# A change to a kernel

A Trainium2 kernel in Tile for eight cores. Each change is traced through the code before it is run; then its result is given, and at the end why.

## The inputs

From the reference program:

~~~python
D_MODEL = 1024
BATCH = 1
SEQ = 256
DEPTH = 2
ATTN_HEAD_DIM = 64
ATTN_HEADS = D_MODEL // 256
ATTN_V_DIM = 2 * ATTN_HEAD_DIM
ATTN_QK_WIDTH = ATTN_HEADS * 2 * ATTN_HEAD_DIM
ATTN_V_WIDTH = ATTN_HEADS * ATTN_V_DIM
Q_BLOCK = 128
ROPE_THETA = 10000.0
SSM_GROUP_CH = 16
SSM_GROUPS = D_MODEL // 32
SSM_WIDTH = SSM_GROUPS * SSM_GROUP_CH
SSM_STATE = 64
SSM_DT_MIN = 1e-3
SSM_DT_MAX = 1e-1
N_BRANCHES = 2
OFF_K = ATTN_QK_WIDTH
OFF_V = OFF_K + ATTN_QK_WIDTH
OFF_U = OFF_V + ATTN_V_WIDTH
OFF_G = OFF_U + SSM_WIDTH
IN_WIDTH = OFF_G + N_BRANCHES * D_MODEL
D_FF = 256 * ((8 * D_MODEL // 3 + 255) // 256)
N_EXPERTS = 8
TOP_K = 2
MOE_BLOCK = 256
RMS_EPS = 1e-6
kernel_name = "hybrid_diffattn_s5_moe_encoder"
~~~

The reference program's inputs, by name, type and shape, before any split over the cores:

~~~text
x: bfloat16 [1, 256, 1024]
norm_mix: bfloat16 [2, 1024]
w_in: bfloat16 [2, 1024, 4096]
attn_lambda: bfloat16 [2, 4, 64]
attn_subln: bfloat16 [2, 128]
ssm_lam_re: bfloat16 [2, 2, 32, 64]
ssm_lam_im: bfloat16 [2, 2, 32, 64]
ssm_log_dt: bfloat16 [2, 2, 32]
ssm_b_re: bfloat16 [2, 2, 32, 64, 16]
ssm_b_im: bfloat16 [2, 2, 32, 64, 16]
ssm_c_re: bfloat16 [2, 2, 32, 16, 64]
ssm_c_im: bfloat16 [2, 2, 32, 16, 64]
ssm_d: bfloat16 [2, 512]
w_glu: bfloat16 [2, 512, 512]
w_branch: bfloat16 [2, 2, 512, 1024]
w_out: bfloat16 [2, 1024, 1024]
norm_ffn: bfloat16 [2, 1024]
ffn_w1: bfloat16 [1, 1024, 2816]
ffn_w3: bfloat16 [1, 1024, 2816]
ffn_w2: bfloat16 [1, 2816, 1024]
moe_router: bfloat16 [1, 1024, 8]
moe_w1: bfloat16 [1, 8, 1024, 2816]
moe_w3: bfloat16 [1, 8, 1024, 2816]
moe_w2: bfloat16 [1, 8, 2816, 1024]
norm_final: bfloat16 [1024]
~~~

## The kernel

This version passes the check below. Parts that the changes do not touch are left out, as marked.

~~~python
import math
from collections import deque
from contextlib import ExitStack
import numpy as np
import ml_dtypes
import concourse.bass as bass
import concourse.tile as tile
from concourse import mybir
BF = mybir.dt.bfloat16
F32 = mybir.dt.float32
ALU = mybir.AluOpType
ACTF = mybir.ActivationFunctionType
AX = mybir.AxisListType
NK = 73
TWO_PI = 6.283185
MAGIC = 12582912.0
EPS = 1e-6
def input_shard_spec():
    ab = ("core_a", "core_b", "hbm")
    return {
        "x": (None, ab, None),
        "ssm_lam_re": (None, None, ab, None),
# ... lines 23 to 45 left out
        for pair in range(2):
# ... lines 47 to 67 left out
def kernel(tc, ins, outs):
    nc = tc.nc
    V, A, G, S, P = nc.vector, nc.scalar, nc.gpsimd, nc.sync, nc.tensor
# ... lines 71 to 74 left out
    RG = [list(range(8))]
    W0, W1, W2, W3 = 2, 3, 6, 8
    with ExitStack() as st:
# ... lines 78 to 86 left out
        def mmps(shape, dt=F32, name="mm"):
            return ps.tile(shape, dt, name=name, tag="mm")
        xb = wk.tile([128, 256], BF, name="xb")
        S.dma_start(out=xb[:], in_=ins["x"].rearrange("o j (fq f) -> (o j fq) f", fq=4))
        cf = cst.tile([128, cf_np.shape[1]], F32, name="cf")
        cb = cst.tile([128, 384], BF, name="cb")
        A.preload_act_table(ACTF.Exp)
        onesf = wk.tile([128, 128], F32, name="onesf")
        V.memset(onesf[:], 1.0)
        neghalf = cst.tile([128, 1], F32, name="neghalf")
        V.memset(neghalf[:], -0.5)
        wd = cst.tile([128, 512], BF, name="wd")
# ... lines 99 to 104 left out
        econ = cst.tile([128, 1], F32, name="econ")
        G.memset(econ[:], math.e)
        def gain(src, name, eng=S):
            t = cst.tile([128, 256], BF, name=name)
            ap = src.rearrange("(fq f) -> fq f", fq=4)
            apb = bass.AP(ap.tensor, ap.offset, [[0, 32], [256, 4], [1, 256]])
            return t, (lambda: eng.dma_start(out=t[:], in_=apb))
# ... lines 112 to 114 left out
        dm = pd.tile([128, 512], F32, name="dm")
        def warm(n_):
            for i_ in range(n_):
                P.matmul(dm[:], wd[:, 0:128], wd[:], start=True, stop=True)
        def smps(shape, dt=F32, name="sm"):
            return pq.tile(shape, dt, name=name, tag="sm")
        raw = []
        def load_raw(l, go, go2):
            pr = wk.tile([8, 128], BF, name=f"pr{l}")
            ld = wk.tile([4, 2], BF, name=f"ld{l}")
            dd = wk.tile([2, 32], BF, name=f"dd{l}")
            bt = wk.tile([128, 2, 4, 16], BF, name=f"bt{l}")
            ct = wk.tile([64, 2, 128], BF, name=f"ct{l}")
            raw.append((pr, ld, dd, bt, ct))
            go(S.dma_start, out=pr[0:4, :], in_=ins["ssm_lam_re"][l].rearrange("d (pair g) p -> (d pair) (g p)", g=2))
            go(S.dma_start, out=pr[4:8, :], in_=ins["ssm_lam_im"][l].rearrange("d (pair g) p -> (d pair) (g p)", g=2))
            go(S.dma_start, out=ld[:], in_=ins["ssm_log_dt"][l].rearrange("d (pair g) -> (d pair) g", g=2))
            E = A if l == 0 else S
            for ri, ncn in enumerate(("ssm_c_re", "ssm_c_im")):
                cs = ins[ncn][l].rearrange("d (pair g) h p -> g (d pair) h p", g=2)
                for g in range(2):
                    go2(E.dma_start, out=ct[:, ri, 64 * g:64 * g + 64], in_=cs[g])
            for ri, nb in enumerate(("ssm_b_re", "ssm_b_im")):
                go2(S.dma_start, out=bt[:, ri], in_=ins[nb][l].rearrange("d (pair g) p h -> (g p) (d pair) h", g=2))
            go2(E.dma_start, out=dd[:], in_=ins["ssm_d"][l].rearrange("(pair c) -> pair c", pair=2))
            go2(E.dma_start, out=lamt[l][:], in_=ins["attn_lambda"][l].partition_broadcast(128))
            if l == 0:
                go2(E.dma_start, out=subln[:], in_=ins["attn_subln"].rearrange("l e -> e l"), allow_slow_non_contiguous=True)
        lamt = [cst.tile([128, 4, 64], BF, name=f"lamt{l}") for l in range(2)]
        subln = cst.tile([128, 2], BF, name="subln")
        raw_late = []
        load_raw(0, lambda f, **k: f(**k), lambda f, **k: raw_late.append((f, k)))
        xn_r = [exb.tile([128, 8, 256], BF, name=f"xn_r{i}") for i in range(2)]
        rs_r = [exb.tile([128, 8, 256], BF, name=f"rs_r{i}") for i in range(2)]
        a_r = [exb.tile([128, 8, 128], BF, name="a_r")] * 2
        s_r = [exb.tile([128, 4, 256], BF, name="s_r")] * 2
        h_r = xn_r[1][:].rearrange("p a f -> p (a f)")
        g_r = exb.tile([128, 2], F32, name="g_r")
# ... lines 153 to 158 left out
        def exchange(dst, src, dst_tile, **pat):
            sem = sems.pop(0)
            inc = cc.remote_dma_broadcast_einops(dst, src, remote_sem=sem, **pat)
            return lambda: cc.wait_inc(sem, inc, acquire=[dst_tile[:]])
# ... lines 163 to 165 left out
        SYNC = mybir.DependencyInfo(mybir.DependencyClass.Sync, mybir.DependencyReason.DATA)
        pending = deque()
        def release(n, marker):
            for _ in range(n):
                if pending:
                    d = pending.popleft()()
                    tc.add_manual_dep(d.ins, marker.ins.name, SYNC, reason="load window")
        def defer(fn, *a, **k):
            pending.append(lambda: fn(*a, **k))
        NC1, NC2 = 256, 256 + 4 * NK + 128
        xcur = wk.tile([128, 256], F32, name="x0", tag="xcur", bufs=2)
# ... lines 177 to 179 left out
        identf, iota = cf[:, 128:256], cf[:, NC2:NC2 + 256]
        identb, tri, ones = cb[:, 0:128], cb[:, 128:256], cb[:, 256:384]
        def load_win(l, go):
            w = ovl.tile([128, 8, 704], BF, name=f"win{l}", offset=0)
            src = ins["w_in"][l].rearrange("(k p) c -> p k c", p=128)
            go[0](S.dma_start, out=w[:, :, 0:64], in_=src[:, :, bass.ds(1536 + pid * 64, 64)])
            go[1](S.dma_start, out=w[:, :, 64:192], in_=src[:, :, bass.ds(512 + head * 128, 128)])
            go[2](S.dma_start, out=w[:, :, 192:320], in_=src[:, :, bass.ds(1024 + head * 128, 128)])
            go[3](S.dma_start, out=w[:, :, 320:448], in_=src[:, :, bass.ds(head * 128, 128)])
            go[4](S.dma_start, out=w[:, :, 448:576], in_=src[:, :, bass.ds(2048 + pid * 128, 128)])
            go[5](S.dma_start, out=w[:, :, 576:704], in_=src[:, :, bass.ds(3072 + pid * 128, 128)])
            return w
        def now(f, **k):
            f(**k)
        win = [load_win(0, [now, defer, defer, defer, defer, defer]), None]
        rk = cst.tile([128, 2, 128], F32, name="ropek")
        defer(S.dma_start, out=rk[:], in_=rope_d[0:256, :].rearrange("(t p) c -> p t c", p=128))
        rq = cst.tile([128, 128], F32, name="ropeq")
        defer(S.dma_start, out=rq[:], in_=rope_d[bass.ds(half * 128 + 256, 128), :])
        def load_mix(l, go):
            def T(shape, name, o):
                return ovl.tile(shape, BF, name=f"{name}{l}", offset=11264 + o)
            wg = T([128, 4, 512], "wg", 0)
            wb0 = T([128, 4, 128], "wb0", 4096)
            wb1 = T([128, 4, 128], "wb1", 5120)
            wo = T([128, 1024], "wo", 6144)
            wgp = ovl.tile([128, 4, 4, 128], BF, name=f"wgp{l}", offset=36864)
            g4 = ins["w_glu"][l].rearrange("(R k x) n -> k R x n", k=4, x=16)
            b4 = ins["w_branch"][l, 1].rearrange("(R k x) n -> k R x n", k=4, x=16)
            for k in range(4):
                go(S.dma_start, out=wg[:, k], in_=g4[k])
            for k in range(4):
                go(S.dma_start, out=wb1[:, k], in_=b4[k])
            go(S.dma_start, out=wb0[:], in_=ins["w_branch"][l, 0].rearrange("(h e) n -> e h n", e=128))
            go(S.dma_start, out=wo[:], in_=ins["w_out"][l])
            def perm():
                for k in range(4):
                    G.tensor_copy(out=wgp[:, :, k].rearrange("p a (R x) -> p a R x", x=16),
                                  in_=wg[:].rearrange("p a (R k x) -> p a k R x", k=4, x=16)[:, :, k])
            return wgp, wb0, wb1, wo, perm
        mixw = [load_mix(0, defer), None]
        wr = cst.tile([128, 8, 8], F32, name="wr")
        wrb = wk.tile([128, 8, 8], BF, name="wrb")
        f1 = ovl.tile([128, 8, 352], BF, name="f1", offset=19456)
        f3 = ovl.tile([128, 8, 352], BF, name="f3", offset=19456 + 5632)
        f2 = ovl.tile([128, 3, 1024], BF, name="f2", offset=19456 + 11264)
        load_raw(1, defer, defer)
        for i, (nm, l) in enumerate((("norm_ffn", 0), ("norm_mix", 1))):
            t_, ld_ = gain(ins[nm][l], f"g{nm}{l}")
            (g_ffn if i == 0 else g_mix)[l] = t_
            pending.append(ld_)
        defer(S.dma_start, out=f1[:], in_=ins["ffn_w1"][0].rearrange("(k p) f -> p k f", p=128))
        defer(S.dma_start, out=f3[:], in_=ins["ffn_w3"][0].rearrange("(k p) f -> p k f", p=128))
        defer(S.dma_start, out=f2[:, 0:2], in_=ins["ffn_w2"][0, 0:256].rearrange("(k p) d -> p k d", p=128))
        defer(S.dma_start, out=f2[0:96, 2], in_=ins["ffn_w2"][0, 256:352])
        defer(S.dma_start, out=cf[:, NC2:], in_=cf_d[:, NC2:])
        defer(S.dma_start, out=cb[:, 128:384], in_=cb_d[:, 128:384])
        defer(S.dma_start, out=wrb[:], in_=ins["moe_router"][0].rearrange("(k p) e -> p k e", p=128))
        g_ffn[1], ld_ = gain(ins["norm_ffn"][1], "gffn1")
        pending.append(ld_)
        g_fin, ld_ = gain(ins["norm_final"], "gfin")
        pending.append(ld_)
        WINDOWS = dict(mixA0=31, mixB0=4, rs0=2, ag1=8, rs1=5, mixA1=11, mixB1=3, rs2=3)
        def insert(at, fn):
            tail = [pending.popleft() for _ in range(at)]
            rest = list(pending)
            pending.clear()
            pending.extend(tail)
            r = fn()
            pending.extend(rest)
            return r
        m1 = big.tile([128, 11, 8, 256], BF, name="m1", offset=0)
        m3a = big.tile([128, 5, 8, 256], BF, name="m3a", offset=45056)
        m3b = None
        mview = [ins[nm][0, 0].rearrange("(k p) (j c) -> j p k c", p=128, c=256) for nm in ("moe_w1", "moe_w3")]
        def load_m(i, j):
            t = m1[:, j] if i == 0 else (m3a[:, j] if j < 5 else m3b[:, j - 5])
            return S.dma_start(out=t, in_=mview[i][j])
        for j in range(11):
            defer(load_m, 0, j)
            defer(load_m, 1, j)
        def rstd_of(ssum_ps, n, name):
            ms = wk.tile([128, 1], F32, name="ms" + name, tag="ms", bufs=2)
            V.tensor_scalar(out=ms[:], in0=ssum_ps, scalar1=1.0 / n, scalar2=EPS, op0=ALU.mult, op1=ALU.add)
            r = wk.tile([128, 1], F32, name="rs" + name, tag="rstd", bufs=2)
            G.tensor_tensor(out=r[:], in0=ms[:], in1=neghalf[:], op=ALU.pow)
            return r
        def norm_rstd(x, name, hook=lambda i: None, w0=W0, w1=W1):
            sq = wk.tile([128, 256], F32, name="sq" + name, tag="sq", bufs=1)
            ss = wk.tile([128, 1], F32, name="ss" + name, tag="ss", bufs=2)
            A.activation(out=sq[:], in_=x[:], func=ACTF.Square, accum_out=ss[:])
            hook(0)
            warm(w0)
            pt = smps([128, 1], name="pt" + name)
            P.matmul(pt[:], blk, ss[:], start=True, stop=True)
            r = rstd_of(pt[:], 1024.0, name)
            hook(1)
            warm(w1)
            return r
        def norm_ag(x, g, dst, name, hook=lambda i: None, w0=W0, w1=W1):
            r = norm_rstd(x, name, hook, w0, w1)
            xn = wk.tile([128, 256], BF, name="xn" + name, tag="xn", bufs=2)
            V.scalar_tensor_tensor(out=xn[:], in0=x[:], scalar=r[:], in1=g[:], op0=ALU.mult, op1=ALU.mult)
            hook(2)
            pt = smps([128, 2, 32, 4], BF, name="tp" + name)
            for dd in range(2):
                P.transpose(pt[:, dd].rearrange("p j q -> p (j q)"), xn[:, dd * 128:(dd + 1) * 128], identb)
            pay = wk.tile([128, 4, 2, 32], BF, name="pay" + name, tag="pay", bufs=2)
            mk_ = V.tensor_copy(out=pay[:], in_=pt[:].rearrange("p d j q -> p q d j"))
            warm(W2)
            exchange(dst[:], pay[:].rearrange("p a b c -> p (a b c)"), dst, repeat="R p f -> S p R f")()
            return mk_
        def rs_send(psums, scale, dst, name, scale_ap=None):
            part = wk.tile([128, 2, 4, 256], BF, name="part" + name, tag="part")
            for t in range(2):
                for n in range(2):
                    o = part[:, t, 2 * n:2 * n + 2].rearrange("p a b -> p (a b)")
                    sc = scale if scale_ap is None else scale_ap[:, t:t + 1]
                    if n == 0:
                        A.activation(out=o, in_=psums[t][n], func=ACTF.Copy, scale=sc)
                    else:
                        mk_ = V.tensor_scalar(out=o, in0=psums[t][n], scalar1=sc, scalar2=None, op0=ALU.mult)
            exchange(dst[:], part[:].rearrange("p t q f -> p (t q) f"), dst,
                     rearrange="R (S q) tf f -> S (q tf) R f", sizes=dict(q=16))()
            return mk_
        def rs_pre(x, name):
            acc = smps([128, 256], name="acc" + name)
            P.matmul(acc[:], identf, x[:], start=True, stop=False)
            return acc
        def rs_recv(acc, src, name):
            for r in range(8):
                P.matmul(acc[:], identb, src[:, r], start=False, stop=(r == 7))
            xn = wk.tile([128, 256], F32, name="x" + name, tag="xcur", bufs=2)
            V.tensor_copy(out=xn[:], in_=acc[:])
            return xn, acc
        mxst = ExitStack()
        wx = mxst.enter_context(tc.sbuf_pool(name="wx", bufs=1))
        smz = wx.tile([128, 2, 4, 4, 32], BF, name="smz")
        V.memset(smz[:], 0.0)
        caz = ovl.tile([128, 2, 4, 8, 32], BF, name="caz", offset=40960)
        V.memset(caz[:], 0.0)
        zw = cst.tile([128, 128], BF, name="zw")
        V.memset(zw[:], 0.0)
        def bc(ap, shape):
            return ap.broadcast_to(shape)
        lams = [None, None]
        def pexp(o, i, shape):
            G.tensor_tensor(out=o, in0=econ[:].broadcast_to(shape) if len(shape) == 2 else econ[:].unsqueeze(2).broadcast_to(shape), in1=i, op=ALU.pow)
        def lam_prep(l):
            lam_init = 0.8 - 0.6 * math.exp(-0.3 * l)
            t = wx.tile([128, 2, 64], F32, name=f"lamp{l}", tag="lamp")
            V.tensor_tensor(out=t[:], in0=lamt[l][:, 0:4:2], in1=lamt[l][:, 1:4:2], op=ALU.mult)
            r = wx.tile([128, 2], F32, name=f"lamr{l}", tag="lamr")
            V.reduce_sum(out=r[:], in_=t[:], axis=AX.X)
            e = wx.tile([128, 2], F32, name=f"lame{l}", tag="lame")
            pexp(e[:], r[:], [128, 2])
            nl = cst.tile([128, 1], F32, name=f"nlam{l}")
            V.tensor_tensor(out=nl[:], in0=e[:, 1:2], in1=e[:, 0:1], op=ALU.subtract)
            V.tensor_scalar(out=nl[:], in0=nl[:], scalar1=-lam_init, scalar2=None, op0=ALU.add)
            lams[l] = nl
        def s5_prep(l, out, wp):
            pr, ld, dd, bt, ct = raw[l]
            n = f"s5_{l}_"
            ldx = wp.tile([4, 2, 64], BF, name=n + "ldx")
            V.tensor_copy(out=ldx[:], in_=bc(ld[:].unsqueeze(2), [4, 2, 64]))
            tp = smps([128, 16], BF, name=n + "tp")
            P.transpose(tp[:, 0:8], pr[:], identb[0:8, 0:8])
            P.transpose(tp[:, 8:12], ldx[:].rearrange("p g q -> p (g q)"), identb[0:4, 0:4])
            par = wp.tile([128, 12], F32, name=n + "par")
            V.tensor_copy(out=par[:], in_=tp[:, 0:12])
            lre, lim, ldt = par[:, 0:4], par[:, 4:8], par[:, 8:12]
            dt = wp.tile([128, 4], F32, name=n + "dt")
            A.activation(out=dt[:], in_=ldt, func=ACTF.Exp)
            yield
            nn = wp.tile([128, 4], F32, name=n + "nn")
            n2 = wp.tile([128, 4], F32, name=n + "n2")
            V.tensor_tensor(out=nn[:], in0=lre, in1=lre, op=ALU.mult)
            V.tensor_tensor(out=n2[:], in0=lim, in1=lim, op=ALU.mult)
            V.tensor_tensor(out=nn[:], in0=nn[:], in1=n2[:], op=ALU.add)
            V.reciprocal(out=nn[:], in_=nn[:])
            rt = wp.tile([128, 2, 4], F32, name=n + "rt")
            V.tensor_tensor(out=rt[:, 0], in0=lre, in1=dt[:], op=ALU.mult)
            V.scalar_tensor_tensor(out=rt[:, 1], in0=lim, scalar=1.0 / (2 * math.pi), in1=dt[:], op0=ALU.mult, op1=ALU.mult)
            mg = wp.tile([128, 4, 9], F32, name=n + "mg")
            V.tensor_tensor(out=mg[:], in0=bc(rt[:, 0].unsqueeze(2), [128, 4, 9]), in1=mult[:, :, 0:9], op=ALU.mult)
            mge = wp.tile([128, 4, 9], F32, name=n + "mge")
            A.activation(out=mge[:], in_=mg[:], func=ACTF.Exp)
            if l == 0:
                A.preload_act_table(ACTF.Sin)
            ua = wp.tile([128, 2, 4, NK], F32, name=n + "ua")
            ua_at = wp.last
            V.tensor_tensor(out=ua[:, 1], in0=bc(rt[:, 1].unsqueeze(2), [128, 4, NK]), in1=mult, op=ALU.mult)
            rr = wp.tile([128, 2, 4, NK], F32, name=n + "rr")
            yield
            V.tensor_scalar(out=ua[:, 0], in0=ua[:, 1], scalar1=0.25, scalar2=None, op0=ALU.add)
            V.tensor_scalar(out=rr[:], in0=ua[:], scalar1=MAGIC, scalar2=-MAGIC, op0=ALU.add, op1=ALU.add)
            yield
            V.tensor_tensor(out=rr[:, :, :, 0:9], in0=ua[:, :, :, 0:9], in1=rr[:, :, :, 0:9], op=ALU.subtract)
            trigs = wp.tile([128, 2, 4, 9], F32, name=n + "trig")
            A.activation(out=trigs[:], in_=rr[:, :, :, 0:9], func=ACTF.Sin, scale=TWO_PI)
            V.tensor_tensor(out=rr[:, :, :, 9:73], in0=ua[:, :, :, 9:73], in1=rr[:, :, :, 9:73], op=ALU.subtract)
            trigb = wx.tile([128, 2, 4, 64], BF, name=n + "trigb", tag="trigb")
            A.activation(out=trigb[:], in_=rr[:, :, :, 9:73], func=ACTF.Sin, scale=TWO_PI)
            A.preload_act_table(ACTF.Silu if l else ACTF.Exp)
            lrn = wp.tile([128, 2, 4], F32, name=n + "lrn")
            V.tensor_tensor(out=lrn[:, 0], in0=lre, in1=nn[:], op=ALU.mult)
            V.tensor_tensor(out=lrn[:, 1], in0=lim, in1=nn[:], op=ALU.mult)
            yield
            pw = wp.tile([128, 2, 4, 9], F32, name=n + "pw")
            for ri in range(2):
                V.tensor_tensor(out=pw[:, ri], in0=mge[:], in1=trigs[:, ri], op=ALU.mult)
            cps = smps([128, 2, 64], BF, name=n + "cps")
            for ri in range(2):
                P.transpose(cps[:, ri], ct[:, ri], identb[0:64, 0:64])
            cT = wp.tile([128, 2, 4, 16], F32, name=n + "cT")
            cv = cps[:].rearrange("p r (c h) -> p r c h", h=16)
            A.activation(out=cT[:], in_=cv, func=ACTF.Copy)
            dx = wp.tile([2, 4, 32], BF, name=n + "dx")
            V.tensor_copy(out=dx[:], in_=bc(dd[:].unsqueeze(1), [2, 4, 32]))
            tpd = smps([128, 2], BF, name=n + "tpd")
            P.transpose(tpd[:], dx[:].rearrange("p g q -> p (g q)"), identb[0:2, 0:2])
            dcol = wp.tile([128, 2], F32, name=n + "dcol")
            V.tensor_copy(out=dcol[:], in_=tpd[:])
            m2 = wp.tile([128, 4, 4, 8, 16], F32, name=n + "m2")
            def prod(eng, o, a, pwv, k0, nk):
                eng.tensor_tensor(out=o, in0=bc(a.unsqueeze(2), [128, 4, nk, 16]),
                                  in1=bc(pwv[:, :, k0:k0 + nk].unsqueeze(3), [128, 4, nk, 16]), op=ALU.mult)
            prod(G, m2[:, 0], cT[:, 0], pw[:, 0], 0, 8)
            prod(G, m2[:, 1], cT[:, 1], pw[:, 1], 0, 8)
            prod(G, m2[:, 2], cT[:, 0], pw[:, 1], 0, 8)
            prod(G, m2[:, 3], cT[:, 1], pw[:, 0], 0, 8)
            arm = wp.tile([128, 4], F32, name=n + "arm")
            V.tensor_scalar(out=arm[:], in0=pw[:, 0, :, 8], scalar1=-1.0, scalar2=None, op0=ALU.add)
            ai = pw[:, 1, :, 8]
            ww = wp.tile([128, 2, 4], F32, name=n + "ww")
            t1 = wp.tile([128, 4, 4], F32, name=n + "t1")
# ... lines 416 to 418 left out
            V.tensor_tensor(out=t1[:, 3], in0=arm[:], in1=lrn[:, 1], op=ALU.mult)
            V.tensor_tensor(out=ww[:, 0], in0=t1[:, 0], in1=t1[:, 1], op=ALU.add)
            V.tensor_tensor(out=ww[:, 1], in0=t1[:, 2], in1=t1[:, 3], op=ALU.subtract)
            yield
            wq = wp.tile([128, 2, 4, 4], F32, name=n + "wq")
            q = wp.tile([128, 4, 4, 4], F32, name=n + "q")
# ... lines 425 to 428 left out
            V.tensor_tensor(out=q[:, 3], in0=wib_, in1=pw[:, 0, :, 0:4], op=ALU.mult)
            V.tensor_tensor(out=wq[:, 0], in0=q[:, 0], in1=q[:, 1], op=ALU.subtract)
            V.tensor_tensor(out=wq[:, 1], in0=q[:, 2], in1=q[:, 3], op=ALU.add)
            yield
            m = wp.tile([128, 4, 4, 4, 16], F32, name=n + "m", at=ua_at)
            smc = wp.tile([128, 2, 4, 4, 16], BF, name=n + "smc")
            prod(V, m[:, 0], bt[:, 0], wq[:, 0], 0, 4)
            prod(V, m[:, 1], bt[:, 1], wq[:, 1], 0, 4)
            yield
            V.tensor_tensor(out=smc[:, 0], in0=m[:, 0], in1=m[:, 1], op=ALU.subtract)
            prod(V, m[:, 2], bt[:, 0], wq[:, 1], 0, 4)
            yield
            prod(V, m[:, 3], bt[:, 1], wq[:, 0], 0, 4)
            V.tensor_tensor(out=smc[:, 1], in0=m[:, 2], in1=m[:, 3], op=ALU.add)
            yield
            sm = smz
            for ri in range(2):
                for g in range(2):
                    hp = slice(64 * g, 64 * g + 64)
                    A.activation(out=sm[hp, ri, :, :, 16 * g:16 * g + 16], in_=smc[hp, ri], func=ACTF.Copy)
            sw = wx.tile([128, 2, 4, 128], BF, name=n + "sw", tag="sw")
            tps = mmps([128, 2, 4, 128], BF, name=n + "tps")
            for ri in range(2):
                for c in range(4):
                    P.transpose(tps[:, ri, c], sm[:, ri, c].rearrange("p b h -> p (b h)"), identb)
            A.activation(out=sw[:], in_=tps[:], func=ACTF.Copy)
            d0 = wx.tile([128, 4, 64], F32, name=n + "d0", tag="d0")
            rho = wp.tile([128, 2, 4], F32, name=n + "rho")
            V.tensor_tensor(out=rho[:, 0], in0=mge[:, :, 8], in1=mge[:, :, 8], op=ALU.mult)
            V.tensor_tensor(out=rho[:, 1], in0=rho[:, 0], in1=rho[:, 0], op=ALU.mult)
            V.tensor_copy(out=d0[:], in_=bc(rho[:, 1].unsqueeze(2), [128, 4, 64]))
            V.memset(d0[:, :, 0:1], 0.0)
            out.update(sw=sw, trigb=trigb, d0=d0)
            yield
            ca = caz
            lam_prep(l)
            cac = wp.tile([128, 2, 4, 8, 16], BF, name=n + "cac", at=ua_at)
            V.tensor_tensor(out=cac[:, 0], in0=m2[:, 0], in1=m2[:, 1], op=ALU.subtract)
            yield
            V.scalar_tensor_tensor(out=cac[:, 1].rearrange("p a b c -> p (a b c)"), in0=m2[:, 2].rearrange("p a b c -> p (a b c)"), scalar=-1.0,
                                   in1=m2[:, 3].rearrange("p a b c -> p (a b c)"), op0=ALU.mult, op1=ALU.subtract)
# ... lines 470 to 488 left out
            tt = wx.tile([128, 2, 4, 32], BF, name=n + "tt", tag="tt")
            tf = wp.tile([128, 2, 4, 32], F32, name=n + "tf")
# ... lines 491 to 494 left out
        class Scratch:
            def __init__(self, base, size):
                self.off, self.end = base, base + size
            def tile(self, shape, dt, name, at=None):
                nb = int(np.prod(shape[1:])) * (2 if dt == BF else 4)
                nb = (nb + 31) // 32 * 32
                if at is None:
                    at = self.off
                    self.off += nb
                    assert self.off <= self.end, (self.off, self.end)
                t = big.tile(shape, dt, name=name, offset=at)
                self.last = at
                return t
        def start_prep(l):
            s5w[l] = {}
            return s5_prep(l, s5w[l], Scratch(45056 + 5 * 4096, 6 * 4096))
        def pump(g, k):
            if g is None:
                return
            for _ in range(k):
                if next(g, 0) == 0:
                    return
        phalf = P.partition_id() % 2
        s5w = [None, None]
        gen0 = start_prep(0)
        def hook0(i):
            if i == 0:
                A.dma_start(out=cf[:, NC1:NC2], in_=cf_d[:, NC1:NC2])
                for f, k in raw_late:
                    f(**k)
                G.affine_select(out=identf, in_=onesf[:], pattern=[[-1, 128]], compare_op=ALU.is_equal, fill=0.0, base=0, channel_multiplier=1)
            else:
                pump(gen0, 1)
        mk_ag0 = norm_ag(xb, g_mix[0], xn_r[0], "mix0", hook0, 0, 0)
        pump(gen0, 5)
        V.tensor_copy(out=xcur[:], in_=xb[:])
        def mixer(l, x, mk0, gen=None):
            with tc.sbuf_pool(name=f"mx{l}", bufs=1) as wm:
                return mixer_(l, x, wm, mk0, gen)
        def mixer_(l, x, wm, mk0, gen):
            n = f"L{l}_"
            X = xn_r[2 * l]
            w = win[l]
            wg, wb0, wb1, wo = mixw[l][:4]
            sp = s5w[l]
            release(WINDOWS[f"mixA{l}"], mk0)
            def mov(k):
                return X[:, :, k * 32:(k + 1) * 32]
            xk = wk.tile([128, 8, 256], BF, name=n + "xk", tag="part")
            for t in range(2):
                V.tensor_copy(out=xk[:, :, 128 * t:128 * t + 128].rearrange("p k (r j) -> p r k j", r=4),
                              in_=X[:, 4 * t:4 * t + 4].rearrange("p r (k j) -> p r k j", k=8))
            ups = mmps([128, 2, 64], name=n + "ups")
            for pair in range(2):
                for k in range(8):
                    for b in range(4):
                        j = 3 - b
                        P.matmul(ups[32 * b:32 * b + 32, pair], w[:, k, pair * 32:(pair + 1) * 32],
                                 X[:, :, k * 32 + j:(k + 1) * 32:4], start=(k == 0), stop=(k == 7), tile_position=(0, 32 * b))
            u = wm.tile([128, 2, 64], BF, name=n + "u", tag="u")
            A.activation(out=u[:], in_=ups[:], func=ACTF.Copy)
            kv = mmps([128, 2, 256], name=n + "kv")
            for t in range(2):
                for k in range(8):
                    P.matmul(kv[:, t], xk[:, k, t * 128:(t + 1) * 128], w[:, k, 64:320], start=(k == 0), stop=(k == 7))
            pump(gen, 2)
            vv = wm.tile([128, 2, 128], BF, name=n + "vv", tag="vv")
            kq = wm.tile([128, 3, 128], BF, name=n + "kq", tag="kq")
            t1 = wm.tile([128, 3, 2, 64], BF, name=n + "rt1", tag="rt1")
            t2 = wm.tile([128, 3, 2, 64], BF, name=n + "rt2", tag="rt2")
            def rope(src, cs, o, nt):
                s4 = src.rearrange("p t (c e) -> p t c e", c=2)
                V.tensor_tensor(out=t1[:, o:o + nt], in0=s4, in1=bc(cs[:, :, 0:64].unsqueeze(2), [128, nt, 2, 64]), op=ALU.mult)
                for h in range(2):
                    V.tensor_tensor(out=t2[:, o:o + nt, :, 32 * h:32 * h + 32], in0=s4[:, :, :, 32 - 32 * h:64 - 32 * h],
                                    in1=bc(cs[:, :, 64 + 32 * h:96 + 32 * h].unsqueeze(2), [128, nt, 2, 32]), op=ALU.mult)
                V.tensor_tensor(out=kq[:, o:o + nt], in0=t1[:, o:o + nt].rearrange("p t c e -> p t (c e)"),
                                in1=t2[:, o:o + nt].rearrange("p t c e -> p t (c e)"), op=ALU.add)
            qp = mmps([128, 128], name=n + "qp")
            for k in range(8):
                P.matmul(qp[:], xk[:, k, bass.ds(phalf * 128, 128)], w[:, k, 320:448], start=(k == 0), stop=(k == 7))
            rope(kv[:, :, 0:128], rk[:], 0, 2)
            pump(gen, 1)
            A.activation(out=vv[:], in_=kv[:, :, 128:256], func=ACTF.Copy)
            rope(qp[:].unsqueeze(1), rq[:].unsqueeze(1), 2, 1)
            sps = mmps([128, 2, 2, 2, 64], name=n + "sps")
            for ri in range(2):
                for d in range(2):
                    for pair in range(2):
                        uu = u[:, pair] if d == 0 else u[:, pair, ::-1]
                        P.matmul(sps[:, ri, d, pair], sp["sw"][:, ri, d * 2 + pair], uu, start=True, stop=True)
            gp = mmps([128, 2, 256], name=n + "gp")
            def gates(g):
                for k in range(8):
                    P.matmul(gp[:, g], w[:, k, 448 + 128 * g:576 + 128 * g], mov(k), start=(k == 0), stop=(k == 7))
            gates(0)
            tp = smps([128, 3, 128], BF, name=n + "kqT")
            for i in range(3):
                P.transpose(tp[:, i], kq[:, i], identb)
            kqT = wm.tile([128, 3, 128], BF, name=n + "kqTs", tag="kqT")
            A.activation(out=kqT[:], in_=tp[:], func=ACTF.Copy)
            trigb = sp["trigb"]
            sv = sps[:].rearrange("p r d pair i -> p r (d pair) i")
            zc = wm.tile([128, 2, 4, 64], F32, name=n + "zc", tag="zc")
            zs = wm.tile([128, 2, 4, 64], F32, name=n + "zs", tag="zs")
            zi = wm.tile([128, 2, 4, 64], F32, name=n + "zi", tag="zi")
# ... lines 601 to 606 left out
            xs = wm.tile([128, 2, 4, 66], BF, name=n + "xs", tag="xs")
            G.memset(xs[:, :, :, 0:1], 0.0)
            pt = wm.tile([128, 2, 256], BF, name=n + "p", tag="p")
            mx = wm.tile([128, 2], F32, name=n + "mx", tag="mx")
            den = wm.tile([128, 2], F32, name=n + "den", tag="den")
# ... lines 612 to 627 left out
            sg = cst.tile([128, 1], F32, name=f"sg{l}")
            V.tensor_scalar(out=sg[:], in0=subln[:, l:l + 1], scalar1=1.0 - lam_init, scalar2=None, op0=ALU.mult)
            mixw[l][4]()
            z = wm.tile([128, 2, 4, 64], BF, name=n + "z", tag="z")
# ... lines 632 to 634 left out
            wT = wm.tile([128, 2, 2, 128], BF, name=n + "wT", tag="wT")
# ... lines 636 to 647 left out
            th = wm.tile([128, 2, 256], BF, name=n + "th", tag="th")
            yc = wm.tile([128, 2, 4, 64], BF, name=n + "yc", tag="yc")
            ys = wm.tile([128, 2, 4, 64], BF, name=n + "ys", tag="ys")
# ... lines 651 to 667 left out
            cl = wm.tile([128, 1], F32, name=n + "cl", tag="cl")
            V.tensor_tensor(out=cl[:], in0=den[:, 1:2], in1=nlam[:], op=ALU.mult)
            o1 = wm.tile([128, 128], F32, name=n + "o1", tag="o1")
            V.tensor_scalar(out=o1[:], in0=op[:, 1], scalar1=cl[:], scalar2=None, op0=ALU.mult)
            V.scalar_tensor_tensor(out=o1[:], in0=op[:, 0], scalar=den[:, 0:1], in1=o1[:], op0=ALU.mult, op1=ALU.add)
            osq = wm.tile([128, 128], F32, name=n + "osq", tag="osq")
            oss = wm.tile([128, 1], F32, name=n + "oss", tag="oss")
            A.activation(out=osq[:], in_=o1[:], func=ACTF.Square, accum_out=oss[:])
            sb = wm.tile([64, 64, 4], BF, name=n + "sb", tag="sb")
# ... lines 677 to 679 left out
            ab = wm.tile([128, 128], BF, name=n + "ab", tag="ab")
# ... lines 681 to 683 left out
            aT = wm.tile([128, 128], BF, name=n + "aT", tag="aT")
# ... lines 685 to 692 left out
            tg = wm.tile([128, 4, 256], BF, name=n + "tg", tag="zc")
            s2 = wm.tile([128, 4, 256], BF, name=n + "s2", tag="zs")
            ba = mmps([128, 256], name=n + "ba")
            m01 = wm.tile([128, 2, 256], F32, name=n + "m0", tag="zi")
# ... lines 697 to 713 left out
            mm = wm.tile([128, 256], BF, name=n + "mm", tag="mmg")
# ... lines 715 to 721 left out
            return rs_send(outp, 0.25, rs_r[2 * l], n + "wo")
        mk_rs0 = mixer(0, xcur, mk_ag0, gen0)
        mixw[1] = insert(5, lambda: load_mix(1, defer))
        release(WINDOWS["rs0"], mk_rs0)
        acc_ = rs_pre(xcur, "L0_mx")
        warm(2)
        gen = start_prep(1)
        pump(gen, 2)
        warm(W3)
        x1, x1p = rs_recv(acc_, rs_r[0], "L0_mx")
        fst = ExitStack()
        fp_ = fst.enter_context(tc.sbuf_pool(name="ffp", bufs=1))
        mk_ag1 = norm_ag(x1p, g_ffn[0], xn_r[1], "ffn0")
        release(WINDOWS["ag1"], mk_ag1)
        pump(gen, 3)
        X = xn_r[1]
        hm = fp_.tile([128, 3, 256], BF, name="hm")
        for f in range(3):
            fw = 128 if f < 2 else 96
            pa = mmps([128, 256], name=f"fa{f}")
            pb = mmps([128, 256], name=f"fb{f}")
            for wt_, pp in ((f1, pa), (f3, pb)):
                for k in range(8):
                    P.matmul(pp[0:fw], wt_[:, k, f * 128:f * 128 + fw], X[:, :, k * 32:(k + 1) * 32], start=(k == 0), stop=(k == 7))
            tb = fp_.tile([128, 256], BF, name=f"ftb{f}", tag="ftb", bufs=2)
            A.activation(out=tb[0:fw], in_=pa[0:fw], func=ACTF.Silu)
            V.tensor_tensor(out=hm[0:fw, f], in0=tb[0:fw], in1=pb[0:fw], op=ALU.mult)
            if f < 2:
                pump(gen, 2 + f)
        outp = [[None, None], [None, None]]
        for t in range(2):
            for nn in range(2):
                o = mmps([128, 512], name=f"f2o{t}{nn}")
                for f in range(3):
                    fw = 128 if f < 2 else 96
                    P.matmul(o[:], hm[0:fw, f, t::2], f2[0:fw, f, nn * 512:(nn + 1) * 512], start=(f == 0), stop=(f == 2))
                outp[t][nn] = o[:]
        mk_rs1 = rs_send(outp, 1.0, rs_r[1], "f2")
        A.preload_act_table(ACTF.Exp)
        release(WINDOWS["rs1"], mk_rs1)
        acc_ = rs_pre(x1, "f2")
        pump(gen, 2)
        warm(W3)
        x2, x2p = rs_recv(acc_, rs_r[1], "f2")
        fst.close()
        mk_ag2 = norm_ag(x2p, g_mix[1], xn_r[2], "mix1")
        pump(gen, 99)
        m3b = big.tile([128, 6, 8, 256], BF, name="m3b", offset=45056 + 5 * 4096)
# ... lines 770 to 775 left out
        m2w = ovl.tile([128, 4, 22, 256], BF, name="m2w", offset=0)
# ... lines 777 to 781 left out
        V.tensor_copy(out=wr[:], in_=wrb[:])
# ... lines 783 to 787 left out
        hb = wo_.tile([128, 256], BF, name="hb")
        V.scalar_tensor_tensor(out=hb[:], in0=x3p[:], scalar=r[:], in1=g_ffn[1][:], op0=ALU.mult, op1=ALU.mult)
        wh = exchange(xn_r[1][:], hb[:], xn_r[1], repeat="R (q tf) f -> S (R q) tf f", sizes=dict(q=16))
        hf = wo_.tile([128, 256], F32, name="hf")
        V.scalar_tensor_tensor(out=hf[:], in0=x3[:], scalar=r[:], in1=g_ffn[1][:], op0=ALU.mult, op1=ALU.mult)
        hT = wo_.tile([128, 4, 2, 32], F32, name="hT")
        pt = smps([128, 2, 32, 4], F32, name="hTp")
        for dd in range(2):
            P.transpose(pt[:, dd].rearrange("p j q -> p (j q)"), hf[:, dd * 128:(dd + 1) * 128], identf)
        V.tensor_copy(out=hT[:], in_=pt[:].rearrange("p d j q -> p q d j"))
# ... lines 798 to 801 left out
        lgs = wo_.tile([16, 2, 8], F32, name="lgs")
        V.tensor_copy(out=lgs[:], in_=lg[:])
        tops = wo_.tile([16, 2, 8], F32, name="tops")
        for t in range(2):
            V.max(out=tops[:, t], in_=lgs[:, t])
        msum = wo_.tile([16, 2, 1], F32, name="msum")
        V.tensor_tensor(out=msum[:], in0=tops[:, :, 0:1], in1=tops[:, :, 1:2], op=ALU.add)
        ga = wo_.tile([16, 2, 8], F32, name="ga")
        V.scalar_tensor_tensor(out=ga[:], in0=bc(msum[:], [16, 2, 8]), scalar=-0.5, in1=lgs[:], op0=ALU.mult, op1=ALU.add)
        gt = wo_.tile([16, 2, 8], F32, name="gt")
        A.activation(out=gt[:], in_=ga[:], func=ACTF.Tanh)
        gm = wo_.tile([16, 2, 8], F32, name="gm")
        V.tensor_tensor(out=gm[:], in0=lgs[:], in1=bc(tops[:, :, 1:2], [16, 2, 8]), op=ALU.is_ge)
        gg = wo_.tile([16, 2, 8], F32, name="gg")
# ... lines 816 to 820 left out
        mk = wo_.tile([128, 2], BF, name="mk")
        V.tensor_scalar(out=mk[:], in0=g_r[:], scalar1=0.0, scalar2=None, op0=ALU.is_gt)
# ... lines 823 to 828 left out
        mkf = wo_.tile([128, 2], F32, name="mkf")
        V.tensor_scalar(out=mkf[:], in0=g_r[:], scalar1=0.0, scalar2=None, op0=ALU.is_gt)
        cnti = wo_.tile([1, 2], mybir.dt.int32, name="cnti")
        V.tensor_scalar(out=cnti[0:1, 0:1], in0=pp[0:1, 2:3], scalar1=1.0, scalar2=None, op0=ALU.max)
        pos = wo_.tile([128, 3], F32, name="poss")
        V.tensor_copy(out=pos[:], in_=pp[:])
        def load_reg(i, mxv):
            rg = P.shape_register(i)
            P.move_shape([rg], [[(1, P.value_load(cnti[0:1, i:i + 1], min_val=1, max_val=mxv))]])
            return rg
        sel = wo_.tile([128, 2, 256], BF, name="sel")
        for t in range(2):
            V.tensor_scalar(out=sel[:, t], in0=iota, scalar1=pos[:, t:t + 1], scalar2=mkf[:, t:t + 1], op0=ALU.is_equal, op1=ALU.mult)
        V.tensor_scalar(out=pos[0:1, 2:3], in0=pos[0:1, 2:3], scalar1=128.0, scalar2=511.0, op0=ALU.is_gt, op1=ALU.mult)
        V.tensor_scalar(out=cnti[0:1, 1:2], in0=pos[0:1, 2:3], scalar1=1.0, scalar2=None, op0=ALU.add)
        rn = load_reg(0, 256)
        xe = wo_.tile([128, 8, 256], BF, name="xe")
# ... lines 846 to 853 left out
        selT = wo_.tile([128, 2, 2, 128], BF, name="selT")
        gs = wo_.tile([128, 2], F32, name="gs")
        he = wo_.tile([128, 22, 256], BF, name="he")
        def wsl(f, k):
            j, h = f // 2, (f % 2) * 128
            a = m1[:, j, k, h:h + 128]
            b = m3a[:, j, k, h:h + 128] if j < 5 else m3b[:, j - 5, k, h:h + 128]
            return a, b
        for f in range(22):
# ... lines 863 to 866 left out
            tb = wo_.tile([128, 256], BF, name=f"mtb{f}", tag="ftb", bufs=2)
# ... lines 868 to 877 left out
        ye = wo_.tile([128, 2, 1024], BF, name="ye")
        outp = [[None, None], [None, None]]
        def finish_db(db, yt):
            tpp = smps([128, 2, 128], BF, name=f"ytp{db}")
            for c in range(2):
                P.transpose(tpp[:, c], yt[:, c * 128:(c + 1) * 128], identb)
            if db % 2 == 0:
                V.tensor_copy(out=ye[:, :, db * 128:(db + 1) * 128], in_=tpp[:])
            else:
                A.activation(out=ye[:, :, db * 128:(db + 1) * 128], in_=tpp[:], func=ACTF.Copy)
        def combine(nn):
            for t in range(2):
                o = mmps([128, 512], name=f"mo{t}{nn}")
                for c in range(2):
                    om, ym = o[:], ye[:, c, nn * 512:(nn + 1) * 512]
                    if c == 1:
                        om, ym = om.shape_from_register(rc), ym.shape_from_register(rc)
                    P.matmul(om, selT[:, c, t], ym, start=(c == 0), stop=(c == 1))
                outp[t][nn] = o[:]
        prev = None
        for db in range(8):
# ... lines 899 to 901 left out
            yt = wo_.tile([128, 256], BF, name=f"yt{db}", tag="yt", bufs=2)
# ... lines 903 to 918 left out
        ob = wo_.tile([128, 256], BF, name="ob")
        V.scalar_tensor_tensor(out=ob[:], in0=x4p[:], scalar=r[:], in1=g_fin[:], op0=ALU.mult, op1=ALU.mult)
        exchange(o_r[:], ob[:], o_r, repeat="R p f -> S p R f")()
        S.dma_start(out=outs[0].rearrange("o (R j) (fq f) -> (o j fq) R f", R=8, fq=4), in_=o_r[:])
~~~

## The check

Each version is built for the chip and then run in the instruction-level simulator with its race detector on. The run must end, and the outputs must be finite and agree with the reference within bounds. A version can fail by a data race, a semaphore race, a deadlock, NaN or inf, wrong values, a read of memory that it has not written, or a refusal by the build. The simulator fills memory that was never written with NaN and refuses most reads of bytes that still belong to an earlier tile. Tile gives a tile its slot at its first write; tiles of one tag take their slots in the order in which the code first writes them, while other ready work may be reordered; a deadlock over slots is found when the kernel is built. The race detector takes semaphore waits and drains, with what follows from them, as order. Queue order serves between TensorE's matmuls and transposes, except in the row-tile case below; on another engine it does not order a compute instruction's write after an earlier compute instruction's read, whatever the distance. It also counts as data races, when nothing orders them, two engines on one PSUM bank and 32-partition quadrant, reads included; two matmuls from different row tiles of one tiling mode into one bank and quadrant; and two Pool instructions in which different Q7 cores both read or both write the same 16 partitions, the cores being counted from each operand's start partition. A wait on an engine's compute instruction covers its earlier compute instructions. Most reads of SBUF or PSUM bytes last written under another tensor's name are refused, padding included.

## Change 1, to the kernel above

~~~diff
--- before.py
+++ after.py
@@ -129,17 +129,16 @@
             go(S.dma_start, out=pr[0:4, :], in_=ins["ssm_lam_re"][l].rearrange("d (pair g) p -> (d pair) (g p)", g=2))
             go(S.dma_start, out=pr[4:8, :], in_=ins["ssm_lam_im"][l].rearrange("d (pair g) p -> (d pair) (g p)", g=2))
             go(S.dma_start, out=ld[:], in_=ins["ssm_log_dt"][l].rearrange("d (pair g) -> (d pair) g", g=2))
-            E = A if l == 0 else S
             for ri, ncn in enumerate(("ssm_c_re", "ssm_c_im")):
                 cs = ins[ncn][l].rearrange("d (pair g) h p -> g (d pair) h p", g=2)
                 for g in range(2):
-                    go2(E.dma_start, out=ct[:, ri, 64 * g:64 * g + 64], in_=cs[g])
+                    go2(S.dma_start, out=ct[:, ri, 64 * g:64 * g + 64], in_=cs[g])
             for ri, nb in enumerate(("ssm_b_re", "ssm_b_im")):
                 go2(S.dma_start, out=bt[:, ri], in_=ins[nb][l].rearrange("d (pair g) p h -> (g p) (d pair) h", g=2))
-            go2(E.dma_start, out=dd[:], in_=ins["ssm_d"][l].rearrange("(pair c) -> pair c", pair=2))
-            go2(E.dma_start, out=lamt[l][:], in_=ins["attn_lambda"][l].partition_broadcast(128))
+            go2(S.dma_start, out=dd[:], in_=ins["ssm_d"][l].rearrange("(pair c) -> pair c", pair=2))
+            go2(S.dma_start, out=lamt[l][:], in_=ins["attn_lambda"][l].partition_broadcast(128))
             if l == 0:
-                go2(E.dma_start, out=subln[:], in_=ins["attn_subln"].rearrange("l e -> e l"), allow_slow_non_contiguous=True)
+                go2(S.dma_start, out=subln[:], in_=ins["attn_subln"].rearrange("l e -> e l"), allow_slow_non_contiguous=True)
         lamt = [cst.tile([128, 4, 64], BF, name=f"lamt{l}") for l in range(2)]
         subln = cst.tile([128, 2], BF, name="subln")
         raw_late = []
@@ -191,7 +190,14 @@
             return w
         def now(f, **k):
             f(**k)
-        win = [load_win(0, [now, defer, defer, defer, defer, defer]), None]
+        def u_first(f, **k):
+            f(**k)
+            for f_, k_ in raw_late[:6]:
+                f_(**k_)
+            for f_, k_ in raw_late[6:]:
+                raw_defer.append((f_, k_))
+        raw_defer = []
+        win = [load_win(0, [u_first, defer, defer, defer, defer, defer]), None]
         rk = cst.tile([128, 2, 128], F32, name="ropek")
         defer(S.dma_start, out=rk[:], in_=rope_d[0:256, :].rearrange("(t p) c -> p t c", p=128))
         rq = cst.tile([128, 128], F32, name="ropeq")
@@ -217,6 +223,8 @@
                     G.tensor_copy(out=wgp[:, :, k].rearrange("p a (R x) -> p a R x", x=16),
                                   in_=wg[:].rearrange("p a (R k x) -> p a k R x", k=4, x=16)[:, :, k])
             return wgp, wb0, wb1, wo, perm
+        for f_, k_ in raw_defer:
+            defer(f_, **k_)
         mixw = [load_mix(0, defer), None]
         wr = cst.tile([128, 8, 8], F32, name="wr")
         wrb = wk.tile([128, 8, 8], BF, name="wrb")
@@ -239,7 +247,7 @@
         pending.append(ld_)
         g_fin, ld_ = gain(ins["norm_final"], "gfin")
         pending.append(ld_)
-        WINDOWS = dict(mixA0=31, mixB0=4, rs0=2, ag1=8, rs1=5, mixA1=11, mixB1=3, rs2=3)
+        WINDOWS = dict(mixA0=34, mixB0=4, rs0=2, ag1=8, rs1=5, mixA1=11, mixB1=3, rs2=3)
         def insert(at, fn):
             tail = [pending.popleft() for _ in range(at)]
             rest = list(pending)
@@ -280,10 +288,10 @@
             r = norm_rstd(x, name, hook, w0, w1)
             xn = wk.tile([128, 256], BF, name="xn" + name, tag="xn", bufs=2)
             V.scalar_tensor_tensor(out=xn[:], in0=x[:], scalar=r[:], in1=g[:], op0=ALU.mult, op1=ALU.mult)
-            hook(2)
             pt = smps([128, 2, 32, 4], BF, name="tp" + name)
             for dd in range(2):
                 P.transpose(pt[:, dd].rearrange("p j q -> p (j q)"), xn[:, dd * 128:(dd + 1) * 128], identb)
+            hook(2)
             pay = wk.tile([128, 4, 2, 32], BF, name="pay" + name, tag="pay", bufs=2)
             mk_ = V.tensor_copy(out=pay[:], in_=pt[:].rearrange("p d j q -> p q d j"))
             warm(W2)
@@ -357,6 +365,7 @@
             V.tensor_tensor(out=n2[:], in0=lim, in1=lim, op=ALU.mult)
             V.tensor_tensor(out=nn[:], in0=nn[:], in1=n2[:], op=ALU.add)
             V.reciprocal(out=nn[:], in_=nn[:])
+            yield
             rt = wp.tile([128, 2, 4], F32, name=n + "rt")
             V.tensor_tensor(out=rt[:, 0], in0=lre, in1=dt[:], op=ALU.mult)
             V.scalar_tensor_tensor(out=rt[:, 1], in0=lim, scalar=1.0 / (2 * math.pi), in1=dt[:], op0=ALU.mult, op1=ALU.mult)
@@ -378,6 +387,12 @@
             trigs = wp.tile([128, 2, 4, 9], F32, name=n + "trig")
             A.activation(out=trigs[:], in_=rr[:, :, :, 0:9], func=ACTF.Sin, scale=TWO_PI)
             V.tensor_tensor(out=rr[:, :, :, 9:73], in0=ua[:, :, :, 9:73], in1=rr[:, :, :, 9:73], op=ALU.subtract)
+            cps = smps([128, 2, 64], BF, name=n + "cps")
+            for ri in range(2):
+                P.transpose(cps[:, ri], ct[:, ri], identb[0:64, 0:64])
+            cT = wp.tile([128, 2, 4, 16], F32, name=n + "cT")
+            cv = cps[:].rearrange("p r (c h) -> p r c h", h=16)
+            A.activation(out=cT[:], in_=cv, func=ACTF.Copy)
             trigb = wx.tile([128, 2, 4, 64], BF, name=n + "trigb", tag="trigb")
             A.activation(out=trigb[:], in_=rr[:, :, :, 9:73], func=ACTF.Sin, scale=TWO_PI)
             A.preload_act_table(ACTF.Silu if l else ACTF.Exp)
@@ -388,12 +403,6 @@
             pw = wp.tile([128, 2, 4, 9], F32, name=n + "pw")
             for ri in range(2):
                 V.tensor_tensor(out=pw[:, ri], in0=mge[:], in1=trigs[:, ri], op=ALU.mult)
-            cps = smps([128, 2, 64], BF, name=n + "cps")
-            for ri in range(2):
-                P.transpose(cps[:, ri], ct[:, ri], identb[0:64, 0:64])
-            cT = wp.tile([128, 2, 4, 16], F32, name=n + "cT")
-            cv = cps[:].rearrange("p r (c h) -> p r c h", h=16)
-            A.activation(out=cT[:], in_=cv, func=ACTF.Copy)
             dx = wp.tile([2, 4, 32], BF, name=n + "dx")
             V.tensor_copy(out=dx[:], in_=bc(dd[:].unsqueeze(1), [2, 4, 32]))
             tpd = smps([128, 2], BF, name=n + "tpd")
@@ -431,27 +440,29 @@
             V.tensor_tensor(out=wq[:, 1], in0=q[:, 2], in1=q[:, 3], op=ALU.add)
             yield
             m = wp.tile([128, 4, 4, 4, 16], F32, name=n + "m", at=ua_at)
-            smc = wp.tile([128, 2, 4, 4, 16], BF, name=n + "smc")
+            sm = smz
+            def comb(ri, i, op):
+                for g in range(2):
+                    hp = slice(64 * g, 64 * g + 64)
+                    V.tensor_tensor(out=sm[hp, ri, :, :, 16 * g:16 * g + 16], in0=m[hp, i], in1=m[hp, i + 1], op=op)
             prod(V, m[:, 0], bt[:, 0], wq[:, 0], 0, 4)
             prod(V, m[:, 1], bt[:, 1], wq[:, 1], 0, 4)
             yield
-            V.tensor_tensor(out=smc[:, 0], in0=m[:, 0], in1=m[:, 1], op=ALU.subtract)
+            comb(0, 0, ALU.subtract)
             prod(V, m[:, 2], bt[:, 0], wq[:, 1], 0, 4)
             yield
             prod(V, m[:, 3], bt[:, 1], wq[:, 0], 0, 4)
-            V.tensor_tensor(out=smc[:, 1], in0=m[:, 2], in1=m[:, 3], op=ALU.add)
-            yield
-            sm = smz
+            comb(1, 2, ALU.add)
+            yield
+            sw = wx.tile([128, 2, 4, 128], BF, name=n + "sw", tag="sw")
             for ri in range(2):
-                for g in range(2):
-                    hp = slice(64 * g, 64 * g + 64)
-                    A.activation(out=sm[hp, ri, :, :, 16 * g:16 * g + 16], in_=smc[hp, ri], func=ACTF.Copy)
-            sw = wx.tile([128, 2, 4, 128], BF, name=n + "sw", tag="sw")
-            tps = mmps([128, 2, 4, 128], BF, name=n + "tps")
-            for ri in range(2):
+                tps = mmps([128, 4, 128], BF, name=n + f"tps{ri}")
                 for c in range(4):
-                    P.transpose(tps[:, ri, c], sm[:, ri, c].rearrange("p b h -> p (b h)"), identb)
-            A.activation(out=sw[:], in_=tps[:], func=ACTF.Copy)
+                    P.transpose(tps[:, c], sm[:, ri, c].rearrange("p b h -> p (b h)"), identb)
+                if ri == 0:
+                    A.activation(out=sw[:, ri], in_=tps[:], func=ACTF.Copy)
+                else:
+                    V.tensor_copy(out=sw[:, ri], in_=tps[:])
             d0 = wx.tile([128, 4, 64], F32, name=n + "d0", tag="d0")
             rho = wp.tile([128, 2, 4], F32, name=n + "rho")
             V.tensor_tensor(out=rho[:, 0], in0=mge[:, :, 8], in1=mge[:, :, 8], op=ALU.mult)
@@ -520,13 +531,11 @@
         def hook0(i):
             if i == 0:
                 A.dma_start(out=cf[:, NC1:NC2], in_=cf_d[:, NC1:NC2])
-                for f, k in raw_late:
-                    f(**k)
                 G.affine_select(out=identf, in_=onesf[:], pattern=[[-1, 128]], compare_op=ALU.is_equal, fill=0.0, base=0, channel_multiplier=1)
             else:
                 pump(gen0, 1)
         mk_ag0 = norm_ag(xb, g_mix[0], xn_r[0], "mix0", hook0, 0, 0)
-        pump(gen0, 5)
+        pump(gen0, 8)
         V.tensor_copy(out=xcur[:], in_=xb[:])
         def mixer(l, x, mk0, gen=None):
             with tc.sbuf_pool(name=f"mx{l}", bufs=1) as wm:
@@ -553,11 +562,19 @@
                                  X[:, :, k * 32 + j:(k + 1) * 32:4], start=(k == 0), stop=(k == 7), tile_position=(0, 32 * b))
             u = wm.tile([128, 2, 64], BF, name=n + "u", tag="u")
             A.activation(out=u[:], in_=ups[:], func=ACTF.Copy)
+            pump(gen, 1)
+            if gen is not None:
+                warm(4)
+            sps = mmps([128, 2, 2, 2, 64], name=n + "sps")
+            for ri in range(2):
+                for d in range(2):
+                    for pair in range(2):
+                        uu = u[:, pair] if d == 0 else u[:, pair, ::-1]
+                        P.matmul(sps[:, ri, d, pair], sp["sw"][:, ri, d * 2 + pair], uu, start=True, stop=True)
             kv = mmps([128, 2, 256], name=n + "kv")
             for t in range(2):
                 for k in range(8):
                     P.matmul(kv[:, t], xk[:, k, t * 128:(t + 1) * 128], w[:, k, 64:320], start=(k == 0), stop=(k == 7))
-            pump(gen, 2)
             vv = wm.tile([128, 2, 128], BF, name=n + "vv", tag="vv")
             kq = wm.tile([128, 3, 128], BF, name=n + "kq", tag="kq")
             t1 = wm.tile([128, 3, 2, 64], BF, name=n + "rt1", tag="rt1")
@@ -574,15 +591,8 @@
             for k in range(8):
                 P.matmul(qp[:], xk[:, k, bass.ds(phalf * 128, 128)], w[:, k, 320:448], start=(k == 0), stop=(k == 7))
             rope(kv[:, :, 0:128], rk[:], 0, 2)
-            pump(gen, 1)
             A.activation(out=vv[:], in_=kv[:, :, 128:256], func=ACTF.Copy)
             rope(qp[:].unsqueeze(1), rq[:].unsqueeze(1), 2, 1)
-            sps = mmps([128, 2, 2, 2, 64], name=n + "sps")
-            for ri in range(2):
-                for d in range(2):
-                    for pair in range(2):
-                        uu = u[:, pair] if d == 0 else u[:, pair, ::-1]
-                        P.matmul(sps[:, ri, d, pair], sp["sw"][:, ri, d * 2 + pair], uu, start=True, stop=True)
             gp = mmps([128, 2, 256], name=n + "gp")
             def gates(g):
                 for k in range(8):
@@ -733,7 +743,7 @@
         fp_ = fst.enter_context(tc.sbuf_pool(name="ffp", bufs=1))
         mk_ag1 = norm_ag(x1p, g_ffn[0], xn_r[1], "ffn0")
         release(WINDOWS["ag1"], mk_ag1)
-        pump(gen, 3)
+        pump(gen, 4)
         X = xn_r[1]
         hm = fp_.tile([128, 3, 256], BF, name="hm")
         for f in range(3):
@@ -747,7 +757,7 @@
             A.activation(out=tb[0:fw], in_=pa[0:fw], func=ACTF.Silu)
             V.tensor_tensor(out=hm[0:fw, f], in0=tb[0:fw], in1=pb[0:fw], op=ALU.mult)
             if f < 2:
-                pump(gen, 2 + f)
+                pump(gen, 2)
         outp = [[None, None], [None, None]]
         for t in range(2):
             for nn in range(2):
~~~

### Trace

1. The diff, hunk by hunk.
   - `load_raw`: the engine choice `E` goes; all late loads of layer 0 use `S.dma_start`. Buffers ct, dd, lamt, subln.
   - `load_win(0, ...)`: `u_first` issues the u window, then `raw_late[:6]`, and puts `raw_late[6:]` into `raw_defer`.
   - Before `mixw`: the `raw_defer` entries enter `pending`.
   - `WINDOWS["mixA0"]` goes from 31 to 34.
   - `norm_ag`: `hook(2)` moves behind the two transposes.
   - `s5_prep`: a new `yield` after the reciprocal; the cps/cT block (tag "sm") moves ahead of trigb; smc is replaced by `comb` writing smz; tps becomes two tiles of tag "mm", evacuated by A and V.
   - `hook0` loses the `raw_late` loop; `pump(gen0, 5)` becomes `pump(gen0, 8)`.
   - Mixer: one pump and a new `warm(4)` come ahead of kv, and sps moves there; two later pumps go.
   - FFN: pumps 3, 2, 3 become 4, 2, 2.

2. Which loads does `raw_late[:6]` hold? For l=0 the `go2` calls run in this order: ct for ri=0 g=0, ri=0 g=1, ri=1 g=0, ri=1 g=1 (indices 0 to 3), bt for ri=0, ri=1 (4, 5), `dd` (6), `lamt[0]` (7), `subln` (8). There are nine entries. The first six are issued inside `load_win`; dd, lamt and subln go to `raw_defer`. `raw_defer = []` runs after the def but before the call, so the name exists. The tiles lamt and subln are created before `load_raw(0, ...)`. The issue itself is sound.

3. Does 34 match the queue? `pending` fills with five win parts, rk and rq (7), three raw entries (10), `load_mix` with 4 + 4 + 2 (20), `load_raw(1)` with 3 + 4 + 2 + 2 (31), two gains (33), f1 (34). Before the change the three raw entries were absent and 31 ended at f1 too. The count agrees, and the later windows and `insert(5, ...)` start at the same item.

4. When are those three deferred loads traced? They sit at positions 8 to 10 of `pending`. Only `release` runs its entries, by `pending.popleft()()`; `insert` runs none of them. The first printed `release` is `release(WINDOWS[f"mixA{l}"], mk0)` at the head of `mixer_`, reached through `mk_rs0 = mixer(0, xcur, mk_ag0, gen0)`. Anything traced before that call precedes the three loads.

5. How far has gen0 run by then? Segments of `s5_prep` after the change:
   - 1: ldx, tp, par, dt.
   - 2: nn, n2, reciprocal (the new `yield`).
   - 3: rt, mg, mge, ua[:, 1].
   - 4: ua[:, 0], rr.
   - 5: trigs, cps, cT, trigb, lrn.
   - 6: pw, dx, tpd, dcol, m2, ww.
   - 7: wq. 8: m[:, 0], m[:, 1]. 9: comb(0). 10: comb(1). 11: sw, d0.

   In `norm_ag(xb, ...)`, `hook(0)` pumps nothing, `hook(1)` runs segment 1 and `hook(2)` segment 2. Then `pump(gen0, 8)` runs segments 3 to 10. `pump` stops only on the default 0, and a bare `yield` gives None, so all eight run. This precedes `mixer(0, ...)`.

6. Who writes `dd` before segment 6? Segment 6 contains `V.tensor_copy(out=dx[:], in_=bc(dd[:].unsqueeze(1), [2, 4, 32]))`. In layer 0, `dd` is `dd0`, a wk tile whose one printed writer is the `S.dma_start(out=dd[:], ...)` entry. By steps 2 and 4 that is entry 8 of `pending`, still unexecuted while `pump(gen0, 8)` runs. Dependencies follow traced order, so this copy has no producer: it reads a tile never written, and the later DMA is only a write after that read. Formerly the loop `for f, k in raw_late: f(**k)` in `hook0(0)` issued it first; that loop is gone. No printed line fills dd0 otherwise. This is a failure on every schedule: dx, then tpd and dcol, take unwritten bytes.

7. Do lamt and subln share the fault? `lam_prep(l)` reads lamt in segment 12. The mixer's `pump(gen, 1)` runs segment 11, after the release; segment 12 is pumped later in left-out lines. The subln read `in0=subln[:, l:l + 1]` is also behind the release. These two close; dd alone is affected.

8. Do ct and bt arrive first? cps reads ct in segment 5 and prod reads bt in segment 8; both loads were traced in `load_win`. Closed by `for f_, k_ in raw_late[:6]`.

9. Does the overlay at `ua_at` still hold? m takes 4·4·4·16·4 = 4096 bytes; ua and rr take 2336 each, so trig begins at 4672 beyond ua_at. cT moves ahead of lrn but stays behind trig. ua and rr were last read in segment 5, m is written from segment 8, and each m[:, i] is written before `comb` reads it. Removing smc frees 1024 bytes. No fault.

10. Is `comb` legal? For g=1 both inputs and the output start at partition 64, so the two SBUF inputs share a quadrant, which is what the Trainium skill's VectorE page asks. The columns of smz that it leaves are zeroed by the memset. Closed.

11. The split tps: [128, 4, 128] BF is 1024 bytes, and PSUM tiles are padded to a bank, so A and V read different banks. In the mixer, sps needs sw of both ri; segment 11, by `pump(gen, 1)`, traces both evacuations first, and `out.update` fills the same dict as `sp`. Old counting also reached sw by the third pump. The tag order is now sps, kv, qp, gp; the pool's depth is in left-out lines, so slot pressure cannot be settled.

12. Layer 1: pumps 2, 4, 2, 2, 2 give twelve segments before 99. Its dd is entry 30 of `pending`, within the 34 released at mixer 0. No repeat there.

13. Weighing: the read of `dd0` in segment 6 ahead of its load is certain and comes early, before the mixer. The unseen depth of tag "mm" is only a possibility. The forecast is a read of memory never written; the NaN it would spread into dcol, or a complaint by the build about a tile without a writer, are the less likely labels for the same fault.

Verdict before the run: it reads memory that it has not written, or goes out of bounds (chance of passing: 3 in 100).

### Result

The version read memory that it had not written, or went out of bounds.

~~~text
concourse.bass_interp.WorkerFailure: Worker process crashed during simulation: 1 (exit code 1), 2 (exit code 1), 3 (exit code 1), 4 (exit code 1), 5 (exit code 1), 6 (exit code 1), 7 (exit code 1), 8 (exit code 1)
Worker 1 raised RuntimeError: Attempt to read data for sbuf tensor dd0_144 (id: 19) accessed memory that's uninitialized
(The other workers' errors are in this exception's `raised`, and on stderr.)
~~~

## Trying a fix

Step 6 found it: `dd0_144` is `dd0`, read uninitialized in segment 6 because its load, `raw_late[6]`, waits in `pending`. The load must be traced before `pump(gen0, 8)`; moving the slice bound to 7 does that, with `mixA0` falling to 33 for the shorter queue.

~~~diff
--- before.py
+++ after.py
@@ -193,7 +193,7 @@
         def u_first(f, **k):
             f(**k)
-            for f_, k_ in raw_late[:6]:
+            for f_, k_ in raw_late[:7]:
                 f_(**k_)
-            for f_, k_ in raw_late[6:]:
+            for f_, k_ in raw_late[7:]:
                 raw_defer.append((f_, k_))
         raw_defer = []
@@ -248,5 +248,5 @@
         g_fin, ld_ = gain(ins["norm_final"], "gfin")
         pending.append(ld_)
-        WINDOWS = dict(mixA0=34, mixB0=4, rs0=2, ag1=8, rs1=5, mixA1=11, mixB1=3, rs2=3)
+        WINDOWS = dict(mixA0=33, mixB0=4, rs0=2, ag1=8, rs1=5, mixA1=11, mixB1=3, rs2=3)
         def insert(at, fn):
             tail = [pending.popleft() for _ in range(at)]
~~~

The dd0 load is now traced inside `load_win`, ahead of the dx copy. Only lamt0 and subln stay deferred, and both are read after the mixer's release. The queue has one entry fewer, so 33 still ends at f1 and `insert(5, ...)` starts where it did. The crash may have hidden a deadlock over the "mm" slots, whose depth is left out, after tps became two tiles and sps moved ahead of kv; that is the main remaining risk. Chance of passing: 85 in 100.

The patched version passed the check.

The run confirms that the patched version passes in the simulator; it was not run on a chip. The patch cures the fault, since the copy now follows its load, and gives up only the deferral of layer 0's `dd`. The forecast says the crash "may have hidden a deadlock"; such a deadlock is found at build, and the failing version had already reached simulation. Layer 1 needs no mending.

## Why change 1 failed

The deciding rule is Tile's: dependencies follow traced order, so a read traced before its tile's load gets no producer, and the later load is only a write after that read.

In the passing kernel, `for f, k in raw_late: f(**k)` in `hook0(0)` traced the load before any segment of `gen0`.

A chip would be harmed too: by this code dx, tpd and dcol would take whatever bytes lay in the tile (not run).

The trace in hindsight. The forecast before the run was right. Step 6 decided it, on the load's place in `raw_late` in step 2, its queue position and the first release in step 4, and the pump count in step 5; these steps hold.

Step 11 left the depth of tag "mm" open and step 13 called it a possibility. The first run already excluded a slot deadlock, which the build would have reported before any simulation.

Step 7 left the place of segment 12 to left-out lines, but it can only come after segment 11, which the mixer pumps behind the release. The patched version keeps lamt and subln deferred, and keeps the split tps and the moved sps; it passes together with them, though no run tested these parts alone.

To carry over. When early loads are split into an immediate slice and a deferred queue, and a generator is pumped before the queue is released, number the loads in the slice and check that each load is traced before the first segment that reads its tile.
